# A change to a kernel

A Trainium2 kernel in raw Bass. Each change is traced through the code before it is run; then its result is given, and at the end why.

## The inputs

From the reference program:

~~~python
D_MODEL = 1024
BATCH = 1
SEQ = 512
DEPTH = 2
DEC_BATCH = 8
DEC_SEQ = 4
PAST_LEN = 4096
PAGE_SIZE = 128
N_HEADS = 4
HEAD_K = 128
HEAD_V = 128
MIX_K = N_HEADS * HEAD_K
MIX_V = N_HEADS * HEAD_V
CONV_W = 4
CONV_DIM = 2 * MIX_K + MIX_V
CHUNK = 64
N_BRANCH = 3
D_FF = -(-8 * D_MODEL // (3 * 256)) * 256
ROPE_BASE = 10000.0
EPS = 1e-6
F_TINY = 1e-30
_SPLITS = (('gdn_q', MIX_K), ('gdn_k', MIX_K), ('gdn_v', MIX_V), ('gdn_z', MIX_V),
           ('gdn_a', N_HEADS), ('gdn_b', N_HEADS),
           ('ret_q', MIX_K), ('ret_k', MIX_K), ('ret_v', MIX_V), ('ret_g', MIX_V),
           ('hg_q', MIX_K), ('hg_f', MIX_K), ('hg_i', MIX_V), ('hg_g', MIX_V),
           ('merge', N_BRANCH * D_MODEL))
N_IN = sum(s for _, s in _SPLITS)
kernel_name = 'hybrid_gdn_retnet_hgrn2_gated_merge_step'
_drawn_inputs = setup_inputs
def setup_inputs(seed: int = 0) -> dict:
    key = jax.random.key(seed)
    ks = jax.random.split(key, 32)
    f32 = jnp.float32
    def nrm(k, shape, s):
        return jax.random.normal(k, shape, f32) * s
    return {
        'x_prompt': nrm(ks[0], (BATCH, SEQ, D_MODEL), 1.0),
        'x_sample': nrm(ks[1], (DEC_BATCH, DEC_SEQ, D_MODEL), 1.0),
        'state_gdn': nrm(ks[2], (DEPTH, DEC_BATCH, N_HEADS, HEAD_K, HEAD_V), 0.1),
        'state_gdn_conv': nrm(ks[3], (DEPTH, DEC_BATCH, CONV_W - 1, CONV_DIM), 1.0),
        'state_ret': nrm(ks[4], (DEPTH, DEC_BATCH, N_HEADS, HEAD_K, HEAD_V), 0.1),
        'state_hgrn': nrm(ks[5], (DEPTH, DEC_BATCH, N_HEADS, HEAD_K, HEAD_V), 0.1),
        'c_prompt': nrm(ks[6], (BATCH, D_MODEL), 1.0),
        'c_sample': nrm(ks[7], (DEC_BATCH, D_MODEL), 1.0),
        'w_in': nrm(ks[8], (DEPTH, D_MODEL, N_IN), D_MODEL ** -0.5),
        'conv_w': nrm(ks[9], (DEPTH, CONV_W, CONV_DIM), CONV_W ** -0.5),
        'gdn_a_log': jnp.log(jax.random.uniform(ks[10], (DEPTH, N_HEADS), f32, 1.0, 16.0)),
        'gdn_dt_bias': nrm(ks[11], (DEPTH, N_HEADS), 0.1),
        'gdn_norm': 1.0 + nrm(ks[12], (DEPTH, HEAD_V), 0.02),
        'hgrn_lb': nrm(ks[13], (DEPTH, MIX_K), 0.5),
        'hgrn_norm': 1.0 + nrm(ks[14], (DEPTH, HEAD_V), 0.02),
        'w_branch': nrm(ks[15], (DEPTH, N_BRANCH, MIX_V, D_MODEL), MIX_V ** -0.5),
        'w_out': nrm(ks[16], (DEPTH, D_MODEL, D_MODEL), D_MODEL ** -0.5),
        'w_ada': nrm(ks[17], (DEPTH, D_MODEL, 6 * D_MODEL), 0.5 * D_MODEL ** -0.5),
        'b_ada': nrm(ks[18], (DEPTH, 6 * D_MODEL), 0.01),
        'norm_mix': 1.0 + nrm(ks[19], (DEPTH, D_MODEL), 0.02),
        'norm_ffn': 1.0 + nrm(ks[20], (DEPTH, D_MODEL), 0.02),
        'w_gate_up': nrm(ks[21], (DEPTH, D_MODEL, 2 * D_FF), D_MODEL ** -0.5),
        'w_down': nrm(ks[22], (DEPTH, D_FF, D_MODEL), D_FF ** -0.5),
        'final_norm': 1.0 + nrm(ks[23], (D_MODEL,), 0.02),
    }
def setup_inputs(seed=0):
    import zlib
    import numpy as np
    out = dict(_drawn_inputs(seed))
    spreads = {}
    factors = {'gdn_dt_bias': 4.085,
     'gdn_norm': 30.067,
     'hgrn_norm': 25.355,
     'norm_ffn': 7.09,
     'final_norm': 8.391}
    for name, (base, spread) in spreads.items():
        noise = np.random.default_rng([zlib.crc32(name.encode()), seed]).standard_normal(out[name].shape)
        drawn = base * np.exp(spread * noise) if base else spread * noise
        out[name] = __import__('jax').numpy.asarray(drawn.astype(out[name].dtype))
    for name, factor in factors.items():
        out[name] = (out[name] * factor).astype(out[name].dtype)
    return out
~~~

## The kernel

This version passes the check below. Parts that the changes do not touch are left out, as marked.

~~~python
from contextlib import ExitStack
import numpy as np
import concourse.bass as bass
from concourse import mybir
F32 = mybir.dt.float32
F32R = mybir.dt.float32r
U32 = mybir.dt.uint32
ALU = mybir.AluOpType
ACT = mybir.ActivationFunctionType
P = 128
D = 1024
DEPTH = 2
# ... lines 13 to 20 left out
KD = D // P
HALF, PH, SH = 272, 256, 16
T = 2 * HALF
NCH = SEQ // P
SW = NS * LS
LEVELS = 7
S_LEVELS = 2
KF = 11
NCQ = 12
# ... lines 30 to 36 stand in the diff
P_BADA = P_NFFN + KD
P_GNORM = P_BADA + 6 * KD
P_HNORM = P_GNORM + 1
P_ALOG = P_HNORM + 1
P_DT = P_ALOG + 1
P_W = P_DT + 1
C_ID = 0
# ... lines 44 to 46 left out
C_SIN = C_COS + T
C_DRET = C_SIN + T
C_IRET = C_DRET + H * P
C_DRETS = C_IRET + H * P
C_END = C_DRETS + H * SW
C_ENDS = C_END + H
C_INCL = C_ENDS + 1
C_INCLS = C_INCL + P
C_SEQ = C_INCLS + P
C_HOT = C_SEQ + NS
C_HEAD = C_HOT + 64
# ... lines 58 to 64 stand in the diff
def constants():
    f = np.float32
    c = np.zeros((P, C_ALL), f)
    c[:, C_ID:C_ID + P] = np.eye(P)
    s, t = np.arange(P)[:, None], np.arange(P)[None, :]
# ... lines 70 to 83 left out
    for h in range(H):
        decay = np.where(s <= t, np.exp(lg[h] * (t - s)), 0.0) * scale
        c[:, C_DRET + h * P:C_DRET + (h + 1) * P] = decay
        own = slice(h * SW, (h + 1) * SW)
# ... lines 88 to 91 left out
    reset = np.ones(T)
# ... lines 93 to 99 left out
    for j in range(2):
        c[:, C_HOT + 32 * j + j] = 1
        c[j::32, C_SPR + j * P:C_SPR + (j + 1) * P] = 1
    for h in range(H):
        c[h::32, C_HEAD + h] = 1
        for k in range(3):
# ... lines 106 to 111 stand in the diff
    def __init__(self, eng, own):
        self.eng, self.own, self.n = eng, own, {}
    def next(self, sem, n=1):
        self.n[sem] = self.n.get(sem, 0) + n
        self.eng.wait_ge(sem, self.n[sem])
# ... lines 117 to 120 left out
    def link(self, ins):
        self.n[self.own] = self.n.get(self.own, 0) + 1
        ins.then_inc(self.own, 1)
    def settle(self):
        self.eng.wait_ge(self.own, self.n[self.own])
def stream():
# ... lines 127 to 133 left out
    def block(name, table, first, count):
        for i in range(count):
# ... lines 136 to 164 left out
for at, (name, _, _) in enumerate(TILES):
# ... lines 166 to 174 left out
class Feed:
    def __init__(self, first):
        self.tile, self.step = first, 0
    def take(self, n, limit):
        while n and self.tile < limit:
            at = self.tile, self.step
# ... lines 181 to 184 left out
            yield at
# ... lines 186 to 193 left out
def trunk(nc, consts_in, x_in, c_in, params_in, fnorm_in, lb_in, conv_in, w_first, w_ret, w_hg, w_merge, w_out,
          w_gu, w_dn, w_ada_first, w_ada, s_gdn, s_ret, s_hg, y_out, gdn_p, conv_out, ret_p, hg_p, gdn_s, ret_s, hg_s):
    ctx = ExitStack()
    def sb(name, shape, dt=F32):
        return ctx.enter_context(nc.sbuf_tensor(name, shape, dt))
    sems = {}
    def sig(name):
        if name not in sems:
            sems[name] = ctx.enter_context(nc.semaphore(name))
        return sems[name]
    X = sb("x", [P, KD, T])
    HH = sb("h_hi_lo", [P, 2, KD, T], F32R)
    raw = sb("w_raw", [P, 2, D])
    whl = sb("w_hi_lo", [P, 2, 2, D], F32R)
    C = sb("consts", [P, C_W])
    PR = sb("params", [P, P_W])
# ... lines 210 to 216 stand in the diff
    SCT = sb("gated_sample", [P, SW])
    SCG = sb("scale_gain", [P, KD, NJ])
    SMP = sb("sample_cols", [P, 16, SW])
    SROW = sb("sample_rows", [P, H, SW])
    RWO = sb("rows", [P, T])
    WORK = sb("work", [P, T])
    with ExitStack() as plain:
        BR = plain.enter_context(nc.sbuf_tensor("tiles", [P, 32 * T], F32))
        R = plain.enter_context(nc.sbuf_tensor("scratch", [P, 16 * T], F32))
    with ExitStack() as split:
        AH = split.enter_context(nc.sbuf_tensor("ffn_hi_lo", [P, 2, KF, T], F32R))
        split.enter_context(nc.sbuf_tensor("between", [P, 18 * T], F32))
        OH = split.enter_context(nc.sbuf_tensor("o_hi_lo", [P, 2, H, T], F32R))
    GP = ctx.enter_context(nc.psum_tensor("gemm_psum", [P, 4, 512], F32))
    B = ctx.enter_context(nc.psum_tensor("mix_psum", [P, 4, 512], F32))
    brt = BR[:, :].rearrange("p (i t) -> p i t", t=T)
    X_flat = X[:, :, :].rearrange("p k t -> p (k t)")
    S8 = X_flat[:, 0:H * NS * P].rearrange("p (h b v) -> p h b v", h=H, b=NS)
    MG = R[:, 0:KD * T].rearrange("p (i t) -> p i t", t=T)
# ... lines 236 to 244 left out
    def cols(c):
        o = c // 2 * HALF + c % 2 * P
        return slice(o, o + P)
# ... lines 248 to 251 left out
    ident = C[:, C_ID:C_ID + P]
    hot = C[:, C_HOT:C_HEAD].rearrange("p (i j) -> p i j", i=2)
    by_head, by_kind = C[:, C_HEAD:C_KIND], C[:, C_KIND:C_KIND + 3]
    spr = C[:, C_SPR:C_SPR + 2 * P].rearrange("p (i j) -> p i j", i=2)
# ... lines 256 to 261 stand in the diff
    onec = MISC[:, 3:4]
    EGE = MISC[:, 16:16 + 2 * H].rearrange("p (c h) -> p c h", c=2)
    def heads(mem, o, w):
        return mem[:, o:o + H * w].rearrange("p (h t) -> p h t", h=H)
    XPW = 3 + SEQ + NS * (3 + LS)
    COW = XPW - 3
    XP = [R[:, i * XPW:(i + 1) * XPW] for i in range(2)]
    CO = [R[:, (2 + i) * XPW:(3 + i) * XPW] for i in range(2)]
    o = 4 * XPW
    sq_l2 = [R[:, o + i * T:o + (i + 1) * T] for i in (0, 1, 6, 7)] + [brt[:, i, :] for i in range(27, 31)]
    A1, A2 = R[0:H, o + 2 * T:o + 3 * T], R[0:H, o + 3 * T:o + 4 * T]
    RESET = R[:, o + 4 * T:o + 5 * T]
    ABROW = R[0:64, o + 5 * T:o + 6 * T]
    o = 7680
    ROW = R[:, o:o + T]
    o += T
    COL = R[:, o:o + 60].rearrange("p (c j) -> p c j", c=5)
    CE = R[:, o + 60:o + 120].rearrange("p (c j) -> p c j", c=5)
    CONV1 = R[:, o + 120:o + 120 + NCQ * 27].rearrange("p (i j) -> p i j", i=NCQ)
    CONV0 = brt[:, 31, 0:NCQ * NS * 3].rearrange("p (i j) -> p i j", i=NCQ)
    GQ, GK, GV, GZ = 0, 4, 8, 12
    RQ, RK, RV, RG = 16, 20, 24, 28
    KK, HQ, HF, HV, HG = 0, 4, 8, 12, 16
    order = ("bgk", "kend", "v", "sc", "a", "t", "u", "x")
    sets = []
    for p in range(2):
        t = {n: heads(R, p * 3840 + i * BLK, P if n != "x" else 64) for i, n in enumerate(order)}
        t.update(eg=t["u"], dt=t["t"], w=t["a"], uv=t["t"])
# ... lines 290 to 294 left out
    small = {n: one(R, i * NAR) for i, n in enumerate(names)}
    o = len(names) * NAR
    for i, n in enumerate(("bgk", "kend", "v")):
        small[n] = one(R, o + i * P)
    small["x"] = small["x"][:, :, 0:64]
    def pair_of(name):
        a = names.index(name) * NAR
        return R[:, a:a + 2 * NAR].rearrange("p (u t) -> p u t", u=2)
    US = small["bgk"]
    rsets = [{"kend": heads(BR, 8 * T + p * 2 * BLK, P), "sc": heads(BR, 8 * T + (2 * p + 1) * BLK, P)} for p in range(2)]
    def compact(tile):
        o = tile * T
        return {n: one(BR, o + i * P) for i, n in enumerate(("sc", "kend", "v"))}
    rsm, hsm = compact(20), compact(24)
    HSC = BR[:, 20 * T:20 * T + NCH * BLK].rearrange("p (c h t) -> p c h t", c=NCH, h=H)
    def by_seq_values(tile):
        return BR[:, tile * T:tile * T + NS * P].rearrange("p (b v) -> p b v", b=NS)
# ... lines 312 to 317 left out
    sq_m = [brt[:, 20, :], WORK[:, :]]
    RSTD = RWO[:, :]
    YP = [brt[:, 21, :], brt[:, 22, :]]
    TN = brt[:, 23:31, :]
# ... lines 322 to 331 stand in the diff
        name, i = source
        if name in ("first", "ret", "hg", "out"):
            return [({"first": w_first, "ret": w_ret, "hg": w_hg, "out": w_out}[name][l, i], 0)]
        m = int(name[-1])
# ... lines 336 to 350 left out
    free = [sig(f"bank_{i}_free") for i in range(4)]
    own = {e: sig(f"{e}_steps") for e in ("vector", "scalar", "gpsimd", "tensor")}
    def gp(tile, p0=0, p1=P):
        return GP[p0:p1, tile % 2 * 2:tile % 2 * 2 + 2, 0:HALF]
    def bank4(b, n=H):
        return B[:, b, 0:n * P].rearrange("p (h t) -> p h t", h=n)
# ... lines 357 to 365 left out
        return S_LEVELS if c == NCH else LEVELS
    def hg_bank(lv, half):
        return 2 * half + lv % 2
    with nc.Block() as block:
# ... lines 370 to 376 stand in the diff
            for s in ("consts_landed", "x_landed", "fnorm_landed"):
                sp.wait_ge(sig(s), 16)
# ... lines 379 to 391 stand in the diff
            dve.wait_ge(sig("lb_landed"), 16)
            top, tot = MISC[:, 8:8 + H], MISC[:, 12:12 + H]
            k.settle()
            k.link(dve.tensor_copy(top, LB[:, 0, :]))
# ... lines 396 to 424 left out
    with nc.Fori(0, DEPTH) as l:
        with nc.Block() as block:
            @block.sync
            def _(sp):
                k = Counts(sp, None)
                sp.dma_start(PR[:, :], params_in[l]).then_inc(sig("params_landed"), 16)
                for i in range(4):
                    sp.dma_start(ada_group[i], w_ada_first[l, i]).then_inc(sig(f"ada_group_landed_{i}"), 16)
                sp.dma_start(CONV0[:, :, :], conv_in[l]).then_inc(sig("conv_landed"), 16)
                sp.dma_start(y_out[:, :, :], X[:, :, :]).then_inc(sig("stored_x"), 16)
                feed = Feed(ROWS_END)
                at = [0]
                def load_slabs(upto):
                    while at[0] < min(upto, len(SLABS)):
                        n = at[0]
                        at[0] += 1
                        words = SLABS[n][1] * P
                        if n >= 2:
                            sp.wait_ge(split_done, n - 1)
                        for src, o in load_parts(l, n):
                            sp.dma_start(raw[:, n % 2, o:o + src.shape[-1]], src).then_inc(landed[n % 2], 16)
# ... lines 446 to 450 left out
                def load_states(n):
                    if n == 0:
                        sp.wait_ge(sig("stored_x"), 16)
                        sp.wait_ge(sig("modulation_ready"), 1)
                    else:
                        sp.wait_ge(sig("stored_sample"), 16 * H * n)
                    for h in range(H):
                        sp.dma_start(S8[:, h], (s_gdn, s_ret, s_hg)[n][l, :, h].rearrange("b k v -> k b v")
                                     ).then_inc(sig("states_landed"), 16)
                def store_prompt(n):
                    k.next(sig("prompt_state_done"))
                    sp.dma_start((gdn_p, ret_p, hg_p)[n][l].rearrange("h k v -> k h v"), ST[:, :, :]
                                 ).then_inc(sig("stored_prompt"), 16)
                def store_states(n):
                    for h in range(H):
                        k.next(sig("sample_state_done"))
                        sp.dma_start((gdn_s, ret_s, hg_s)[n][l, :, h].rearrange("b k v -> k b v"), S8[:, h]
                                     ).then_inc(sig("stored_sample"), 16)
                def load_ada(j):
                    s = j % ADA_SLOTS
                    if j >= ADA_SLOTS:
                        sp.wait_ge(sig("ada_used"), j - ADA_SLOTS + 1)
                    sp.dma_start(ada_slot[s], w_ada[l, j]).then_inc(sig(f"ada_landed_{s}"), 16)
# ... lines 474 to 485 stand in the diff
                            ada += 1
                feed.tile = CONV_END
                fill(KD, Z_END)
                sp.wait_ge(sig("conv_saved"), 1)
                sp.dma_start(conv_out[l], CONV1[:, :, :]).then_inc(sig("stored_conv"), 16)
# ... lines 491 to 503 left out
                sp.wait_ge(sig("stored_sample"), 16 * H * 3)
                sp.dma_start(X[:, :, :], y_out[:, :, :]).then_inc(sig("x_back"), 16)
                drain(len(TILES))
                sp.wait_ge(sig("stored_conv"), 16)
                sp.wait_ge(sig("stored_prompt"), 16 * 3)
# ... lines 509 to 520 left out
            def _(pe):
                k = Counts(pe, own["tensor"])
                pe.nop().then_inc(sig("square_slot_free"), 2)
                def acquire(b):
                    k.next(free[b])
                def k_tile(tile, step, fresh=None):
# ... lines 527 to 536 left out
                    for p, (a, b) in enumerate(((0, 0), (0, 1), (1, 0))):
                        for h in range(2):
                            mm = pe.matmul(GP[:, 2 * (tile % 2) + h, 0:HALF], whl[:, n % 2, a, j * P:(j + 1) * P],
                                           rhs[:, b, step, h * HALF:(h + 1) * HALF],
                                           start=step == 0 and p == 0, stop=last and p == 2)
                    if j == kt - 1:
                        mm.then_inc(slab_done, 1)
# ... lines 544 to 547 left out
                def drain(limit, fresh=None, count=0):
# ... lines 549 to 553 left out
                def per_head(bank, product, done=None, n=H):
                    acquire(bank)
                    for h in range(n):
                        mm = product(h)
                    mm.then_inc(done or full[bank], 1)
# ... lines 559 to 564 left out
                def square_sum(i, count, lhs, rows, sq):
# ... lines 566 to 569 left out
                    for h in range(2):
                        mm = pe.matmul(B[0:rows, h, 0:HALF], lhs, sq[i % 2][:, h * HALF:(h + 1) * HALF],
                                       start=i == 0, stop=i == count - 1)
                    mm.then_inc(sig("square_slot_free"), 1)
                def four_sums(sq, j, first, last):
# ... lines 575 to 578 left out
                    for h in range(2):
                        for i in range(H):
                            mm = pe.matmul(B[32 * i:32 * i + 32, h, 0:HALF], hot[:, j, :], sq[i][:, h * HALF:(h + 1) * HALF],
                                           start=first, stop=last, skip_group_check=True)
                    if last:
                        mm.then_inc(sig("sums_done"), 1)
# ... lines 585 to 590 left out
                def out_and_state(b0, qg, sc, kend, val):
                    acquire(b0)
                    for h in range(H):
                        pe.matmul(hcol(b0, h), ST[:, h, :], qg[h], start=True, stop=False)
                        mm = pe.matmul(hcol(b0, h), val[h], sc[:, h, :], start=False, stop=True)
                    mm.then_inc(full[b0], 1)
                    per_head(b0 + 1, lambda h: pe.matmul(hcol(b0 + 1, h), kend[h], val[h], start=True, stop=True))
                def read_states(bank, queries):
                    for half in range(2):
                        acquire(bank + half)
                        for h in range(H):
                            mm = pe.matmul(B[32 * h:32 * h + 32, bank + half, :], queries[:, h * SW:(h + 1) * SW],
                                           S8[:, h, 4 * half:4 * half + 4, :], start=True, stop=True, skip_group_check=True)
                        mm.then_inc(full[bank + half], 1)
                def pick(out, read, fresh):
                    o4 = out.rearrange("p (h b t) -> p h b t", h=H, b=NS)
                    for b in range(NS):
                        mm = pe.matmul(o4[:, :, b, :], read[:, b, :], pick_seq[:, :, b, :], start=fresh,
                                       stop=fresh or b == NS - 1, skip_group_check=True)
                    return mm
                def sample_outputs(n, limit):
# ... lines 612 to 614 left out
                    if n == 0:
# ... lines 616 to 629 left out
                        k.peek(free[1])
# ... lines 631 to 634 left out
                    k.peek(free[0])
                    k.peek(free[1])
                    acquire(2)
                    pe.matmul(hcol(2, 0), val, sc, start=True, stop=False, skip_group_check=True)
                    pick(hcol(2, 0), QS[n][0], False).then_inc(full[2], 1)
                def sample_states(n, half):
# ... lines 641 to 643 left out
                    for h in range(H):
                        p0 = 32 * h
                        acquire(h)
                        pe.matmul(B[:, h, :], ke[p0:p0 + 32, 0, :], UM[n][p0:p0 + 32, 4 * half:4 * half + 4, :],
                                  start=True, stop=True).then_inc(full[h], 1)
                def out_norm(n, limit):
                    if n == 1:
                        k.next(sig("outputs_ready"))
                        for i in range(H):
                            for h in range(2):
                                b = 2 * (i % 2) + h
                                acquire(b)
                                pe.matmul(B[:, b, 0:HALF], ones, brt[:, RQ + i, h * HALF:(h + 1) * HALF],
# ... lines 657 to 662 left out
                    for half in range(2):
                        four_spreads(0, half)
                        fill(2, limit)
                    fill(1, limit)
# ... lines 667 to 685 stand in the diff
                    j = ada[0]
# ... lines 687 to 704 stand in the diff
                        four_sums(sq_l2[H:2 * H], 1, False, True)
                    if n == GATE_TURN:
# ... lines 707 to 713 stand in the diff
                          ).then_inc(full[3], 1)
                k.next(sig("rows_ready"))
                for j in (1, 0):
                    for half in range(2):
# ... lines 718 to 723 left out
                def gdn_gates(c):
                    nh, t, b0 = gdn_parts(c)
                    for bank, p0 in ((b0, 0), (b0 + 1, 32)):
                        if c == NCH:
                            per_head(bank, lambda h: pe.matmul(
                                hcol(bank, 0), ones[p0:p0 + H, :], SROW[p0:p0 + H, :, :].rearrange("p h t -> p (h t)"),
                                start=True, stop=True), n=1)
                        else:
                            per_head(bank, lambda h: pe.matmul(hcol(bank, h), sel[p0:p0 + H, h, :], ROW[p0:p0 + H, cols(c)],
                                                               start=True, stop=True))
                def gdn_products(c, against):
                    nh, t, b0 = gdn_parts(c)
                    kk, r = tiles_of(c, GK, 4), tiles_of(c, *against)
                    per_head(b0, lambda h: pe.matmul(hcol(b0, h), kk[h], r[h], start=True, stop=True), n=nh)
                def gdn_level(chunks, lv, limit):
                    m = 1 << lv
                    parts = [(c,) + gdn_parts(c) for c in chunks]
                    def columns(bank, h):
                        return hcol(bank, h, 64).rearrange("p (n t) -> p n t", t=m)
                    for c, nh, t, b0 in parts:
                        if lv == 0:
                            k.next(sig(f"decayed_keys_{c % 2}"))
                        else:
                            k.peek(free[b0 + 1])
                        per_head(b0, lambda h: pe.matmul(
                            columns(b0, h), t["a"][:, h, :],
                            even((ident.unsqueeze(1) if lv == 0 else t["t"][:, h:h + 1, :]), m)[:, 0],
# ... lines 751 to 764 left out
                def gdn_finish(c, limit):
# ... lines 766 to 776 left out
                    for h in range(H):
                        pe.matmul(hcol(b0 + 1, h), t["u"][:, h, :], t["v"][:, h, :], start=True, stop=False)
                        mm = pe.matmul(hcol(b0 + 1, h), t["w"][:, h, :], ST[:, h, :], start=False, stop=True)
                    mm.then_inc(full[b0 + 1], 1)
# ... lines 781 to 824 left out
                def ret_scores(c):
                    nh, t, b0 = ret_parts(c)
                    kk, q = tiles_of(c, RK, 4), tiles_of(c, RQ, 0)
# ... lines 828 to 855 left out
                def hg_level(lv, half):
                    m = 1 << lv
                    k.next(sig(f"hg_factors_{half}"))
                    bank = hg_bank(lv, half)
                    acquire(bank)
                    for j in range(2):
                        at = cols(2 * half + j)
                        for h in range(H):
                            o = (j * H + h) * 64
                            mm = pe.matmul(B[:, bank, o:o + 64].rearrange("p (n t) -> p n t", t=m), brt[:, KK + h, at],
                                           odd(brt[:, HQ + h:HQ + h + 1, at], m)[:, 0], start=True, stop=True)
                    mm.then_inc(full[bank], 1)
# ... lines 868 to 924 left out
                drain(BASE["silu0"], sig("h_ready"), KD)
# ... lines 926 to 928 left out
                for h in range(2):
                    mm = pe.matmul(B[:, h, 0:HALF], ones, sq_m[0][:, h * HALF:(h + 1) * HALF], start=True, stop=True)
                mm.then_inc(sig("x_sums"), 1)
                drain(BASE["down0"], sig("h_ready"), KD)
# ... lines 933 to 936 left out
            def _(dve):
                k = Counts(dve, own["vector"])
                def release(*banks):
                    k.settle()
                    for b in banks:
                        dve.nop().then_inc(free[b], 1)
                def say(name):
                    k.settle()
                    dve.nop().then_inc(sig(name), 1)
# ... lines 946 to 958 left out
                def modulate(shift, scale, gain):
# ... lines 960 to 981 left out
                    for i in range(KD):
                        k.settle()
                        if i + 1 < KD:
                            if i:
                                dve.wait_ge(sig("h_ready"), h_base[0] + i)
                            whole(i + 1)
                        k.next(sig("h_hi"))
                        dve.tensor_tensor(prompt(HH[:, 1, i, :]), prompt(YP[i % 2]), prompt(HH[:, 0, i, :]).bitcast(F32),
                                          ALU.subtract).then_inc(sig("h_ready"), 1)
                    h_base[0] += KD
                h_base = [0]
                def add_gated(tile, gate, squares=False):
# ... lines 994 to 1005 left out
                    dve.nop().then_inc(buf_free[tile % 2], 1)
# ... lines 1007 to 1021 left out
                def forget(tile):
                    i = TILES[tile][1]
                    wait_evacuated(tile)
                    f, kk = brt[:, HF + i, :], brt[:, KK + i, :]
# ... lines 1026 to 1030 left out
                def branch(tile, n):
# ... lines 1032 to 1039 left out
                    dve.nop().then_inc(buf_free[tile % 2], 1)
# ... lines 1041 to 1058 left out
                for b in range(4):
                    dve.nop().then_inc(free[b], 1)
                dve.nop().then_inc(sig("rope_slot_free"), 2)
                dve.nop().then_inc(sig("merge_slot_free"), 2)
# ... lines 1063 to 1188 left out
                def update_state(decay, c, bank):
# ... lines 1190 to 1194 left out
                    dve.nop().then_inc(sig("prompt_state_done" if c == NCH - 1 else "state_ready"), 1)
# ... lines 1196 to 1219 left out
                def sample_states(n, half):
# ... lines 1221 to 1223 left out
                    for h in range(H):
                        k.next(full[h])
                        if n == 1:
                            at = S8[:, h, 4 * half:4 * half + 4, :].rearrange("p b v -> p (b v)")
# ... lines 1228 to 1236 left out
                        if half:
                            dve.nop().then_inc(sig("sample_state_done"), 1)
                def out_norm(n, limit):
# ... lines 1240 to 1260 left out
                    for half in range(2):
# ... lines 1262 to 1264 left out
                        dve.nop().then_inc(sig("o_value"), 1)
# ... lines 1266 to 1273 left out
                def low_part(z, half):
                    k.next(sig("o_hi"))
                    at = slice(half * HALF, (half + 1) * HALF)
# ... lines 1277 to 1318 left out
                def gdn_columns(c, lv):
# ... lines 1320 to 1325 left out
                    if lv:
                        ins.then_inc(free[b0], 1)
                    else:
# ... lines 1329 to 1331 left out
                        dve.tensor_tensor(te, te, x.unsqueeze(3), ALU.add).then_inc(free[b0], 1)
                    k.skip(full[b0])
                def gdn_add(c, lv):
# ... lines 1335 to 1338 left out
                    dve.tensor_tensor(te, te, B[:, b0 + 1, 0:nh * 64].rearrange("p (h n t) -> p h n t", h=nh, t=m),
                                      ALU.add).then_inc(free[b0 + 1], 1)
# ... lines 1341 to 1404 left out
                def ret_scores(c):
                    nh, t, b0 = ret_parts(c)
                    at = C_DRETS if c == NCH else C_DRET
# ... lines 1408 to 1449 left out
                def place_level(sc, bank, w, n, lv):
# ... lines 1451 to 1453 left out
                    dve.copy_predicated(odd(sc, m), bc(keep.unsqueeze(1), data.shape), data).then_inc(free[bank], 1)
                def hg():
                    q, kk, ff = (brt[:, i:i + H, :] for i in (HQ, KK, HF))
# ... lines 1457 to 1463 left out
                    for half in range(2):
                        for c in (2 * half, 2 * half + 1):
                            k.next(full[c])
                            dve.tensor_tensor(HSC[:, c], bank4(c), bc(ident.unsqueeze(1), [P, H, P]), ALU.mult
                                              ).then_inc(free[c], 1)
# ... lines 1469 to 1472 left out
                    for lv in range(LEVELS):
                        for half in range(2):
                            bank = hg_bank(lv, half)
# ... lines 1476 to 1482 left out
                    dve.tensor_tensor(hsm["sc"], bank4(0, 1), ident.unsqueeze(1), ALU.mult).then_inc(free[0], 1)
# ... lines 1484 to 1508 left out
                def low_merged(i):
                    k.next(sig("m_hi"))
                    dve.tensor_tensor(HH[:, 1, i, :], MG[:, i, :], HH[:, 0, i, :].bitcast(F32), ALU.subtract
                                      ).then_inc(sig("h_ready"), 1)
# ... lines 1513 to 1527 left out
                dve.nop().then_inc(sig("ffn_slot_free"), 1)
                for f in range(2):
                    if f:
                        dve.wait_ge(slab_done, last_slab(BASE["silu1"] - 1) + 1)
                    for i in range(KF):
# ... lines 1533 to 1537 left out
                        dve.nop().then_inc(buf_free[tile % 2], 1)
                        dve.nop().then_inc(sig("ffn_slot_free"), 1)
# ... lines 1540 to 1546 left out
            def _(act):
                k = Counts(act, own["scalar"])
                def f(out, in_, func, **kw):
                    return act.activation(out, in_, func, **kw)
# ... lines 1551 to 1554 left out
                    f(slot, tile, ACT.Square).then_inc(sig("square_ready"), 1)
                def squares(tiles, slots):
                    for tile, slot in zip(tiles, slots):
                        f(slot, tile, ACT.Square).then_inc(sig("square_ready"), 1)
                def root(scale, sums=None):
# ... lines 1560 to 1563 left out
                    f(halves(RWO[:, :]), B[:, 0:2, 0:HALF], ACT.Sqrt, scale=scale, bias=epsc).then_inc(sig("root_ready"), 1)
# ... lines 1565 to 1572 left out
                def evacuate(tile):
                    name, i, _ = TILES[tile]
                    if name == "rope":
# ... lines 1576 to 1579 left out
                        f(halves(tmp[64:P, :]), gp(tile, 0, 64), ACT.Copy).then_inc(sig("swapped"), 1)
                    elif name == "ret_v":
                        take(tile, brt[:, RV + i, :], ACT.Copy)
                    elif name == "gdn_z":
                        take(tile, brt[:, GZ + i, :], ACT.Silu)
                    elif name == "ret_g":
                        take(tile, brt[:, RG + i, :], ACT.Silu)
# ... lines 1587 to 1595 left out
                    elif name == "hg_v":
                        take(tile, brt[:, HV + i, :], ACT.Copy)
                    elif name == "hg_q":
                        take(tile, brt[:, HQ + i, :], ACT.Copy)
# ... lines 1600 to 1613 left out
                    fills[b] += n
                act.wait_ge(sig("params_landed"), 16)
                f(neg_a, PR[0:H, P_ALOG:P_ALOG + 1], ACT.Exp).then_inc(sig("a_exp"), 1)
                for i in range(KD):
                    square(X[:, i, :], sq_m[i % 2])
# ... lines 1619 to 1625 stand in the diff
                    i, xp = n - 1, XP[n % 2]
                    xs = xp[:, 3 + SEQ:].rearrange("p (b t) -> p b t", b=NS)
                    if n > 2:
                        act.wait_ge(sig("conv_done"), n - 2)
                    wait_tile(n)
                    f(halves(xp[:, 3:3 + SEQ]), gp(n)[:, :, 0:PH], ACT.Copy)
                    f(xs[:, :, 3:].rearrange("p (a b) t -> p a b t", a=2), by_seq(gp(n)[:, :, PH:HALF]), ACT.Copy
                      ).then_inc(buf_free[n % 2], 1)
                    f(xs[:, :, 0:3], CONV0[:, i, :].rearrange("p (b t) -> p b t", b=NS), ACT.Copy
# ... lines 1635 to 1637 left out
                    f(c1[:, 0:3], xp[:, SEQ:SEQ + 3], ACT.Copy)
                    ins = f(c1[:, 3:].rearrange("p (b t) -> p b t", b=NS), xs[:, :, 4:7], ACT.Copy)
# ... lines 1640 to 1644 left out
                def conv_output(n):
# ... lines 1646 to 1648 left out
                    f(prompt(tile), halves(co[:, 0:SEQ]), ACT.Silu)
                    for a in range(2):
                        ins = f(sample(tile)[:, a].rearrange("p (b t) -> p b t", t=LS), conv_samples(co, a), ACT.Silu)
                    ins.then_inc(sig("conv_slot_free"), 1)
# ... lines 1653 to 1661 stand in the diff
                        k.next(sig("gate_args"))
                        k.link(f(A2, A2, ACT.Exp))
                        k.settle()
                        f(A2, A2, ACT.Ln, bias=onec[0:H, :])
# ... lines 1666 to 1687 left out
                def gdn_level(chunks, lv, limit):
# ... lines 1689 to 1695 left out
                    for c in chunks:
                        nh, t, b0 = gdn_parts(c)
                        filled(b0)
                        f(t["u"], bank4(b0, nh), ACT.Copy).then_inc(free[b0], 1)
# ... lines 1700 to 1705 left out
                def sample_outputs(n, limit):
                    for j, read in enumerate(QS[n]):
                        for half in range(2):
                            filled(2 * j + half)
                            f(read[:, 4 * half:4 * half + 4, :].rearrange("p b v -> p (b v)"), B[:, 2 * j + half, :], ACT.Copy
                              ).then_inc(free[2 * j + half], 1)
                    if n == 0:
# ... lines 1713 to 1716 left out
                        act.nop().then_inc(free[1], 1)
                        act.nop().then_inc(sig("ut_copied"), 1)
# ... lines 1719 to 1724 left out
                def gdn_finish(c, limit):
                    nh, t, b0 = gdn_parts(c)
                    filled(b0)
                    f(t["w"], bank4(b0, nh), ACT.Copy, scale=-1.0).then_inc(free[b0], 1)
# ... lines 1729 to 1733 left out
                    f(t["uv"], bank4(b0 + 1), ACT.Copy).then_inc(free[b0 + 1], 1)
# ... lines 1735 to 1737 left out
                def outputs(c, bank, first):
                    filled(bank)
                    f(brt[:, first:first + H, cols(c)], bank4(bank), ACT.Copy).then_inc(free[bank], 1)
# ... lines 1741 to 1774 left out
                def out_norm(n, limit):
# ... lines 1776 to 1787 left out
                    for half in range(2):
                        k.next(sig("o_value"))
                        z, at = (GZ, RG, HG)[n], slice(half * HALF, (half + 1) * HALF)
                        f(OH[:, 0, :, at], brt[:, z:z + H, at], ACT.Copy).then_inc(sig("o_hi"), 1)
# ... lines 1792 to 1797 left out
                def ret():
                    fill(2, M0_END)
                    def turn(c):
# ... lines 1801 to 1804 left out
                        f(v, bank4(b0 + 1, nh), ACT.Copy).then_inc(free[b0 + 1], 1)
# ... lines 1806 to 1823 left out
                def hg():
# ... lines 1825 to 1828 left out
                    for c in range(NCH):
                        k.next(sig("values_turned"))
                        f(brt[:, HV:HV + H, cols(c)], bank4(c), ACT.Copy).then_inc(free[c], 1)
# ... lines 1832 to 1836 left out
                    for c in range(NCH):
                        k.next(sig("keys_turned"))
                        f(brt[:, KK:KK + H, cols(c)], bank4(c), ACT.Copy).then_inc(free[c], 1)
# ... lines 1840 to 1842 left out
                    f(hsm["v"], bank4(1, 1), ACT.Copy).then_inc(free[1], 1)
                    for c in range(NCH):
# ... lines 1845 to 1848 left out
                        elif c == 2:
                            k.next(sig("keys_turned"))
                            f(hsm["kend"], bank4(1, 1), ACT.Copy).then_inc(free[1], 1)
# ... lines 1852 to 1863 left out
                for i in range(KD):
                    k.next(sig("merged"))
                    f(HH[:, 0, i, :], MG[:, i, :], ACT.Copy).then_inc(sig("m_hi"), 1)
                k.next(sig("x_sums"))
                f(halves(RSTD), B[:, 0:2, 0:HALF], ACT.Sqrt, scale=1.0 / D, bias=epsc).then_inc(sig("root_ready"), 1)
# ... lines 1869 to 1874 left out
    with nc.Block() as block:
# ... lines 1876 to 1885 left out
        def _(pe):
            for i in range(KD):
                pe.wait_ge(sig("square_ready"), i + 1)
                for h in range(2):
                    mm = pe.matmul(B[:, h, 0:HALF], ones, sq_m[i % 2][:, h * HALF:(h + 1) * HALF],
                                   start=i == 0, stop=i == KD - 1)
                mm.then_inc(sig("square_slot_free"), 1)
# ... lines 1893 to 1902 left out
        def _(sp):
            for i in range(KD):
                sp.wait_ge(sig("y_ready"), i + 1)
                sp.dma_start(y_out[:, i, :], X[:, i, :]).then_inc(sig("stored_y"), 16)
            sp.wait_ge(sig("stored_y"), 16 * KD)
# ... lines 1908 to 1982 left out
~~~

## The check

Each version is built for the chip and then run in the instruction-level simulator with its race detector on. The run must end, and the outputs must be finite and agree with the reference within bounds. A version can fail by a data race, a semaphore race, a deadlock, NaN or inf, wrong values, a read of memory that it has not written, or a refusal by the build. The simulator fills memory that was never written with NaN and refuses most reads of bytes that still belong to an earlier tile. The race detector takes semaphore waits and drains, with what follows from them, as order. Queue order serves between TensorE's matmuls and transposes, except in the row-tile case below; on another engine it does not order a compute instruction's write after an earlier compute instruction's read, whatever the distance. It also counts as data races, when nothing orders them, two engines on one PSUM bank and 32-partition quadrant, reads included; two matmuls from different row tiles of one tiling mode into one bank and quadrant; and two Pool instructions in which different Q7 cores both read or both write the same 16 partitions, the cores being counted from each operand's start partition. A wait on an engine's compute instruction covers its earlier compute instructions. Most reads of SBUF or PSUM bytes last written under another tensor's name are refused, padding included.

## Change 1, to the kernel above

~~~diff
--- before.py
+++ after.py
@@ -30,7 +30,7 @@
 NJ = 1 + NS
 BLK = H * P
 LEVEL_FILL = (1, 1, 1)
-GATE_TURN = 10
+GATE_TURN = 11
 P_CONV = 0
 P_NMIX = P_CONV + NCQ * CONV_W
 P_NFFN = P_NMIX + KD
@@ -58,7 +58,8 @@
 C_KIND = C_HEAD + H
 C_SEL = C_KIND + 4
 C_SPR = C_SEL + H * P
-C_ONE = C_SPR + 2 * P
+C_JOIN = C_SPR + 2 * P
+C_ONE = C_JOIN + 16
 C_W = C_ONE + P
 C_RESET = C_W
 C_ALL = C_RESET + T
@@ -106,6 +107,8 @@
             c[32 * k + h, C_KIND + k] = 1
         for p0 in (0, 32):
             c[p0 + h, C_SEL + h * P:C_SEL + (h + 1) * P] = 1
+    for j in range(NJ):
+        c[j::32, C_JOIN + j] = 1
     c[:, C_ONE:C_W] = 1
     return c
 class Counts:
@@ -210,7 +213,7 @@
     MOD = sb("mod", [P, 6 * KD, NJ])
     LB = sb("lb", [P, DEPTH, H])
     LBC = sb("lb_layer", [P, 2, H])
-    CS = sb("silu_c", [P, KD, NJ])
+    CS = sb("silu_c", [P, KD, 32])
     ST = sb("state", [P, H, P])
     FN = sb("final_norm", [P, KD])
     MISC = sb("misc", [P, 64])
@@ -256,6 +259,7 @@
     pick_seq = ident.rearrange("p (h b t) -> p h b t", h=H, b=NS)
     sel = C[:, C_SEL:C_SPR].rearrange("p (i j) -> p i j", i=H)
     ones = C[:, C_ONE:C_W]
+    join = C[:, C_JOIN:C_JOIN + NJ]
     keys_by_query = C[:, C_UP:C_COS].bitcast(U32).rearrange("p (l t) -> p l t", l=LEVELS)
     neg_a = MISC[0:H, 1:2]
     epsc = MISC[:, 2:3]
@@ -322,10 +326,14 @@
     YS = WORK[:, 0:KD * SW].rearrange("p (a i t) -> p a i t", a=2, i=KD)
     ADG = 4
     ada_group = [BR[:, 0:ADG * D], BR[:, ADG * D:2 * ADG * D], R[:, 0:ADG * D], R[:, ADG * D:2 * ADG * D]]
-    ADR = BR[0:NJ, 16 * T:16 * T + 2 * D]
-    ADA_SLOTS = 4
+    ADR = BR[:, 16 * T:16 * T + 2 * D]
+    ADA_SLOTS = 7
+    ADA_EARLY = 4
     ada_slot = [BR[:, 12 * T + i * D:12 * T + (i + 1) * D] for i in range(ADA_SLOTS)]
-    ADA_STEPS = (1, 4, 6)
+    ada_part = [R[:, 6640 + i * 512:7152 + i * 512] for i in range(2)]
+    ADA_STEPS = (3, 5, 6)
+    ADA_LOT = len(ADA_STEPS)
+    ADA_LOTS = -(-4 * KD // ADA_LOT)
     PAIRS = ((0, 1), (2, 3))
     def load_parts(l, n):
         source, kt = SLABS[n]
@@ -370,7 +378,7 @@
         @block.sync
         def _(sp):
             sp.dma_start(LB[:, :, :], lb_in[:, :, :]).then_inc(sig("lb_landed"), 16)
-            sp.dma_start(CS[:, :, :], c_in[:, :, :]).then_inc(sig("c_landed"), 16)
+            sp.dma_start(SCG[:, :, :], c_in[:, :, :]).then_inc(sig("c_landed"), 16)
             sp.dma_start(FN[:, :], fnorm_in[:, :]).then_inc(sig("fnorm_landed"), 16)
             sp.dma_start(C[:, :], consts_in[:, 0:C_W]).then_inc(sig("consts_landed"), 16)
             sp.dma_start(X[:, :, :], x_in[:, :, :]).then_inc(sig("x_landed"), 16)
@@ -379,13 +387,14 @@
         @block.scalar
         def _(act):
             act.wait_ge(sig("c_landed"), 16)
-            act.activation(CS[:, :, :], CS[:, :, :], ACT.Silu)
+            act.activation(CS[:, :, 0:NJ], SCG[:, :, :], ACT.Silu)
             act.wait_ge(sig("lb_shifted"), 1)
             act.activation(LB[:, :, :], LB[:, :, :], ACT.Exp).then_inc(sig("lb_exp"), 1)
         @block.vector
         def _(dve):
             k = Counts(dve, own["vector"])
             k.link(dve.memset(MISC[:, :], 0.0))
+            k.link(dve.memset(CS[:, :, NJ:], 0.0))
             k.settle()
             k.link(dve.memset(epsc, EPS))
             k.link(dve.memset(onec, 1.0))
@@ -474,12 +483,16 @@
                 load_slabs(3)
                 sp.wait_ge(sig("ada_turned"), 1)
                 sp.dma_start(RESET, consts_in[:, C_RESET:C_RESET + T]).then_inc(sig("reset_landed"), 16)
-                for j in range(ADA_SLOTS):
+                for j in range(ADA_EARLY):
                     load_ada(j)
                 load_states(0)
                 ada = ADA_SLOTS
                 for n in range(CONV_END):
                     load_slabs(n + 4)
+                    if n == 0:
+                        sp.wait_ge(sig("h_ready"), KD)
+                        for j in range(ADA_EARLY, ADA_SLOTS):
+                            load_ada(j)
                     for _ in ADA_STEPS if n else ():
                         if ada < 4 * KD:
                             load_ada(ada)
@@ -667,19 +680,24 @@
                     for half in range(2):
                         sample_states(n, half)
                         fill(4, limit)
+                def conditioned(bank, at, w):
+                    for kk in range(KD):
+                        p0 = 32 * (kk % 4)
+                        mm = pe.matmul(B[p0:p0 + 32, bank, at], CS[:, kk, :], w[:, kk, :], start=kk < 4, stop=kk >= 4,
+                                       skip_group_check=True)
+                    return mm
                 for i in range(KD):
                     square_sum(i, KD, ones, P, sq_m)
                 for i in range(2 * KD // ADG):
                     acquire(2 + i % 2)
                     pe.wait_ge(sig(f"ada_group_landed_{i}"), 16)
                     w = ada_group[i].rearrange("p (k m) -> p k m", k=KD)
-                    for kk in range(KD):
-                        mm = pe.matmul(B[0:NJ, 2 + i % 2, :], CS[:, kk, :], w[:, kk, :], start=kk == 0, stop=kk == KD - 1)
+                    mm = conditioned(2 + i % 2, slice(0, 4 * P), w)
                     mm.then_inc(sig("ada_group_used"), 1)
                 acquire(2)
                 k.peek(free[3])
                 for i in range(2 * KD):
-                    mm = pe.transpose(B[:, 2, i * NJ:(i + 1) * NJ], ADR[:, i * P:(i + 1) * P], ident[0:NJ, 0:NJ])
+                    mm = pe.matmul(B[:, 2, i * NJ:(i + 1) * NJ], ADR[:, i * P:(i + 1) * P], join, start=True, stop=True)
                 mm.then_inc(sig("ada_turned"), 1)
                 ada = [0]
                 def ada_tile():
@@ -687,18 +705,28 @@
                     if j == 4 * KD:
                         return
                     ada[0] += 1
-                    if j == 0:
-                        acquire(2)
+                    if j % ADA_LOT == 0:
+                        acquire(3)
                     pe.wait_ge(sig(f"ada_landed_{j % ADA_SLOTS}"), 16 * (j // ADA_SLOTS + 1))
                     w = ada_slot[j % ADA_SLOTS].rearrange("p (k m) -> p k m", k=KD)
-                    for kk in range(KD):
-                        mm = pe.matmul(B[:, 2, j * NJ:(j + 1) * NJ], w[:, kk, :], CS[:, kk, :], start=kk == 0, stop=kk == KD - 1)
+                    p0 = j % ADA_LOT * P
+                    mm = conditioned(3, slice(p0, p0 + P), w)
                     mm.then_inc(sig("ada_used"), 1)
+                def ada_join(g):
+                    k.next(sig("ada_lot_copied"))
+                    if g == 0:
+                        acquire(2)
+                    for j in range(g * ADA_LOT, min((g + 1) * ADA_LOT, 4 * KD)):
+                        o = j % ADA_LOT * P
+                        mm = pe.matmul(B[:, 2, j * NJ:(j + 1) * NJ], ada_part[g % 2][:, o:o + P], join, start=True, stop=True)
+                    mm.then_inc(sig("ada_lot_joined"), 1)
                 for n in range(CONV_END):
                     for tile, step in feed.take(KD, CONV_END):
                         k_tile(tile, step, sig("h_ready") if n == 0 else None)
                         if n and step in ADA_STEPS:
                             ada_tile()
+                    if 2 <= n <= ADA_LOTS:
+                        ada_join(n - 2)
                     if n == 7:
                         four_sums(sq_l2[0:H], 0, True, False)
                     elif n == 10:
@@ -707,7 +735,8 @@
                         k.next(sig("gate_rows_ready"))
                         per_head(3, lambda c: pe.transpose(B[:, 3, c * P:(c + 1) * P], ROW[:, cols(c)], ident))
                 fill(2, Z_END)
-                pe.wait_ge(sig("ada_used"), 4 * KD)
+                ada_join(ADA_LOTS - 1)
+                pe.wait_ge(sig("ada_lot_joined"), ADA_LOTS)
                 pe.nop().then_inc(full[2], 1)
                 acquire(3)
                 pe.matmul(B[:, 3, 0:3], SROW[:, :, :].rearrange("p h t -> p (h t)"), by_kind, start=True, stop=True
@@ -1619,7 +1648,7 @@
                 root(1.0 / D)
                 for i in range(2 * KD // ADG):
                     k.next(sig("ada_group_used"))
-                    f(ADR[:, i * 4 * P:(i + 1) * 4 * P], B[0:NJ, 2 + i % 2, :], ACT.Copy).then_inc(free[2 + i % 2], 1)
+                    f(ADR[:, i * 4 * P:(i + 1) * 4 * P], B[:, 2 + i % 2, :], ACT.Copy).then_inc(free[2 + i % 2], 1)
                 high_parts(0)
                 act.wait_ge(sig("conv_landed"), 16)
                 def conv_input(n):
@@ -1653,9 +1682,21 @@
                     if i < 2 * H:
                         act.wait_ge(sig("conv_slot_free"), n)
                         squares([tile], [sq_l2[i]])
+                def ada_copy(g):
+                    count = min(ADA_LOT, 4 * KD - g * ADA_LOT)
+                    act.wait_ge(sig("ada_used"), g * ADA_LOT + count)
+                    if g >= 2:
+                        act.wait_ge(sig("ada_lot_joined"), g - 1)
+                    k.link(f(ada_part[g % 2][:, 0:count * P], B[:, 3, 0:count * P], ACT.Copy))
+                    k.settle()
+                    act.nop().then_inc(free[3], 1)
+                    act.nop().then_inc(sig("ada_lot_copied"), 1)
+                ada_copy(0)
                 conv_input(1)
                 for n in range(1, NCQ + 1):
                     if n < NCQ:
+                        if n < ADA_LOTS:
+                            ada_copy(n)
                         conv_input(n + 1)
                     conv_output(n)
                     if n == 5:
~~~

### Trace

1. Hunks in order.
 - GATE_TURN goes 10 to 11.
 - C_JOIN adds 16 columns before C_ONE, filled with ones at rows j, 32+j, 64+j, 96+j of column j.
 - CS grows to [P, 8, 32], and `join` is a view of C.
 - ADR covers 128 partitions, there are 7 ada slots, and `ada_part` gives two 512-column pieces of R. Steps become (3, 5, 6), lots hold 3, and ADA_LOTS = 11.
 - c_in lands in SCG, ACT writes CS columns 0:9, and DVE zeroes the rest.
 - SP loads slots 4..6 after `h_ready` reaches 8.
 - PE gets `conditioned`, join matmuls in place of transposes, lots in bank 3 and joins into bank 2.
 - ACT gets a wider ADR copy and `ada_copy`.

2. Space. Does the growth of 736 + 64 bytes fit? Per partition, X, HH, raw and whl take 17408 + 34816 + 8192 + 16384 = 76800. PR through SROW takes 464 + 1728 + 32 + 32 + 1024 + 2048 + 32 + 256 + 128 + 288 + 2048 + 512 = 8592. RWO and WORK take 4352, and tiles plus scratch take 48T·4 = 104448. That is 194192 without C. With 128 + 7·128 columns ahead of `C_COS`, C_W is 4517, or 18068 bytes, giving 212260 against about 212,800. The three left-out lines can hold one further table. With 128 columns the total is 212772, which still fits. With 256 it would not, and those lines decide. The printed ones show no overflow.

3. New constants. `join` ends at C_JOIN + 9, inside its 16 columns and below C_ONE. The prologue DMA takes `consts_in[:, 0:C_W]`, so it is loaded. The memset of CS columns 9..31 and the ACT write of 0..8 touch different bytes, and the block end precedes PE's reads. SCG has c_in's [P, 8, 9] shape, and ACT reads it after `c_landed`.

4. Arithmetic of `conditioned`. The stationary operand is CS[:, kk, :] (128 by 32) and the moving one is w[:, kk, :]. Output goes to partitions 32·(kk%4). Quadrant 0 gets kk=0 with start, then kk=4 accumulating; quadrant 3 gets kk=3 and kk=7. The Trainium skill's page on PSUM says a starting matmul clears bits over the bank in the written quadrants only. The four open groups therefore do not disturb each other. A lot's second tile at columns 128:256 clears bits under the first, but that one is finished and its data stay. All use K=128, so there is one row tile. Rows 9..31 come from zeros, and all 128 partitions are written before ACT reads them.

5. Join. Lhs [128, 128 features] times join [128, 9] gives out[f, j] = the sum over q of part[32q+j, f]. That is the layout the old transposes and direct products left. ADR's four groups fill columns 0..2047, and acquire(2) plus peek(free[3]) cover the last copies. ADR at 8704..10752 misses ada_group[1], which ends at 8192.

6. Lot bookkeeping. In PE trip n=1, j=0,1,2 make lot 0. Trip n=6 has j=15,16,17, lot 5. Trip n=11 has j=30,31, lot 10, and at n=12 the function returns. ACT copies lot 0 before conv_input(1), then lots 1..10 at its trips 1..10, all eleven. Lot 10 waits for `ada_used` 30+2 = 32. PE joins g=0..9 at n=2..11 and g=10 after the fill.

7. Bank 3. Bank groups i=1,3 take free[3] values 1 and 2, and ACT raises it to 3. Lot 0 acquires at 3, and copy(0) raises it to 4 after `settle`. Lot 10 acquires at 13 and copy(10) gives 14, which the gate transpose at n=11 takes. With GATE_TURN at 11, lot 10 is over before the transposes, and no lot follows while DVE holds the bank. ACT and PE are never in bank 3 together.

8. Bank 2. acquire(2) in `ada_join(0)` waits for the release after the first 16 joins were read. The bank is then held until `pe.wait_ge(sig("ada_lot_joined"), ADA_LOTS)` and the full[2] nop. The wait makes the nop a real completion signal.

9. Where does `ada_part` lie? XPW = 3+512+56 = 571, so the base of the following area is 2284. sq_l2's last piece ends at 2284 + 8·544 = 6636. The parts are 6640..7152 and 7152..7664, and ROW starts at 7680. No named neighbour is touched. ada_group[3] covered these bytes, but copy(0) waits on `ada_used`, a later PE instruction than the group reads. Reuse: copy(2) waits for joined 1, so join(0) has read part 0. Set 1's t and u overlap the parts. Their printed products follow join(10) in PE order.

10. Slots. Slot i begins at 6528 + 1024i, and slot 6 ends at 13696, inside tile 25. Slots 4..6 overlap YP (tiles 21, 22), TN (23..30) and sq_m[0] (20). Could a DMA overwrite TN during modulation? SP waits for `h_ready` 8, which the eighth low-part subtract gives, after `h_hi` and after every earlier DVE step. The sample part of `modulate` is left out; nothing printed reads TN later. Conv outputs use tiles 0..11, the second sq_l2 tiles 27..30, CONV0 tile 31. Z, starting at tile 12, comes after PE has read the last slot.

11. Slot loads. At SP n=1, j=7,8,9 wait for `ada_used` 1,2,3, which PE reaches in its trip 1 on slots 0..2. Slabs through 4 were issued first. PE trip 3 wants 6,7,8, present by then. Each slot has one load outstanding on its own semaphore, so 16·(j//7+1) is unambiguous.

12. Is there a cycle between ACT and PE? ACT trip n waits for PE's ada tiles in trip n+1. That PE trip needs the buffer freed by conv_input(n−1), already issued. PE's lot n also needs copy(n−1), one ACT trip earlier. Join(n−2) in PE trip n wants a copy whose tiles are from trip n−1. copy(g) wants join(g−2), made in PE trip g. The sums at n=10 want squares through conv_output(8), which ACT does before copy(9). The gate turn wants copy(10), after conv_output(9). A DVE wait on full[3] ahead of its ninth convolution would close a cycle; DVE's lines are left out and none printed shows it.

13. Weighing. Values, banks and counts agree. The riskiest new access is the DMA into slots 4..6 over YP and TN, closed by `sp.wait_ge(sig("h_ready"), KD)`. Leftover doubt sits in the narrow space margin and DVE's unseen gate position. The forecast is a pass.

Verdict before the run: it passes the check (chance of passing: 79 in 100).

### Result

The version passed the check. It also gave the right result on a Trainium2 chip.

## Why change 1 passed

A near version failed with a data race:

~~~text
RaceCondition: Single-core race (core 0)
READ(scratch) without proper synchronization with prior op WRITE(scratch) which is Activation instruction #70, but this READ is only synchronized with Activation instructions through #61.
Prior Instruction I-14575 : ACT Activation wait:S[conv_slot_free]>=4 out=[dt.float32@scratch_set+6092:[[8704, 128], [1, 544]]] in=[dt.float32@tiles_set+1632:[[17408, 128], [1, 544]], 0, 1, 0] func=ActivationFunctionType.Square  update:S[square_ready]++1
[cut]
~~~

From that version to this one:

~~~diff
--- before.py
+++ after.py
@@ -328,8 +328,8 @@
     ada_group = [BR[:, 0:ADG * D], BR[:, ADG * D:2 * ADG * D], R[:, 0:ADG * D], R[:, ADG * D:2 * ADG * D]]
     ADR = BR[:, 16 * T:16 * T + 2 * D]
-    ADA_SLOTS = 8
+    ADA_SLOTS = 7
     ADA_EARLY = 4
     ada_slot = [BR[:, 12 * T + i * D:12 * T + (i + 1) * D] for i in range(ADA_SLOTS)]
-    ada_part = [R[:, 6624 + i * 512:7136 + i * 512] for i in range(2)]
+    ada_part = [R[:, 6640 + i * 512:7152 + i * 512] for i in range(2)]
     ADA_STEPS = (3, 5, 6)
     ADA_LOT = len(ADA_STEPS)
~~~

The easiest place to break is the packing in scratch. `sq_l2` places its fourth slot, index 3, at 2284 + 7·544 = 6092, so it ends at 6636. This version starts `ada_part` at 6640, and its second half ends at 7664, below `ROW` at 7680. Every square therefore lies outside both parts.

The near version started part 0 at 6624, which shares the 12 columns 6624..6636 with that slot. Its message shows the write as a Square to `scratch_set+6092` of 544 columns, waiting on `conv_slot_free` 4. That is `squares([tile], [sq_l2[i]])` for i = 3, issued in `conv_output(4)`. The unnamed reader is likely the lot 4 join matmul on `ada_part[0]`. `ada_copy(4)` comes before that Square on ACT, and the join waits only for `ada_lot_copied`. The message agrees: the read is synchronised through Activation #61, the Square is #70. The rule is the checker's: a read and another engine's write of the same bytes must be ordered, one before the other, by semaphore waits or drains, with what follows from them.

The same diff drops an eighth slot. It would have spanned 13696..14720 and crossed tile 27, a `sq_l2` slot starting at 14688. No message printed shows that overlap failing by itself.

Reuse is closed by `act.wait_ge(sig("ada_lot_joined"), g - 1)`, and the late slots by `sp.wait_ge(sig("h_ready"), KD)`.

The trace in hindsight. Step 9 decided it, with the 6636 end against the 6640 start. Step 9 is incomplete: set 1's `x`, at 7424..7680, also overlaps part 1. Step 10 omits that slot 4, starting at 10624, meets the last 128 columns of `ADR`, which the earlier wait on `ada_turned` covers. Steps 2, 10 and 12 rested on left-out lines: the constant table between C_ID and C_COS, the sample part of `modulate`, and DVE's gate position. The pass settles the space, race and deadlock doubts for this version; the chip run confirms the result there. Step 13 named the slot DMA as riskiest, while the near failure was in `ada_part`.

To carry over. When new staging buffers are packed into a shared scratch tensor, compute each live neighbour's end in elements, and check every write to overlapping columns against the exact wait that the reader makes.
